# A change to a kernel

A Trainium2 kernel in raw Bass. Each change is traced through the code before it is run; then its result is given, and at the end why.

## The inputs

From the reference program:

~~~python
D_MODEL = 2048
BATCH = 1
SEQ = 256
DEPTH = 2
N_MIXERS = 2
HEAD_DIM = 128
FOX_HEADS = D_MODEL // HEAD_DIM
DIFF_HEADS = D_MODEL // (2 * HEAD_DIM)
D_FF = 256 * ((8 * D_MODEL // 3 + 255) // 256)
CONV_WIDTH = 3
NUM_BUCKETS = 32
MAX_DISTANCE = 128
Q_BLOCK = 128
NORM_EPS = 1e-6
SUBLN_EPS = 1e-5
N_FOX = (DEPTH + 1) // 2
N_DIFF = DEPTH // 2
kernel_name = "hybrid_fox_diffattn_convffn"
_drawn_inputs = setup_inputs
def setup_inputs(seed: int = 0) -> dict:
    key = jax.random.key(seed)
    ks = jax.random.split(key, 20)
    n = jax.random.normal
    D, F = D_MODEL, D_FF
    return {
        "x": n(ks[0], (BATCH, SEQ, D), jnp.float32),
        "attn_norm": 1.0 + 0.02 * n(ks[1], (DEPTH, D), jnp.float32),
        "ffn_norm": 1.0 + 0.02 * n(ks[2], (DEPTH, D), jnp.float32),
        "final_norm": 1.0 + 0.02 * n(ks[3], (D,), jnp.float32),
        "fox_w_in": n(ks[4], (N_FOX, D, 4 * D + FOX_HEADS), jnp.float32) * D ** -0.5,
        "fox_b_f": jax.random.uniform(ks[5], (N_FOX, FOX_HEADS), jnp.float32, 1.0, 4.0),
        "fox_qk_norm": 1.0 + 0.02 * n(ks[6], (N_FOX, 2, HEAD_DIM), jnp.float32),
        "fox_w_out": n(ks[7], (N_FOX, D, D), jnp.float32) * D ** -0.5,
        "diff_w_in": n(ks[8], (N_DIFF, D, 3 * D), jnp.float32) * D ** -0.5,
        "diff_lambda": 0.1 * n(ks[9], (N_DIFF, 4, HEAD_DIM), jnp.float32),
        "diff_subln": 1.0 + 0.02 * n(ks[10], (N_DIFF, 2 * HEAD_DIM), jnp.float32),
        "diff_w_out": n(ks[11], (N_DIFF, D, D), jnp.float32) * D ** -0.5,
        "rel_bias": 0.5 * n(ks[12], (NUM_BUCKETS, DIFF_HEADS, 2), jnp.float32),
        "ffn_w_in": n(ks[13], (DEPTH, D, 2 * F), jnp.float32) * D ** -0.5,
        "ffn_conv_w": n(ks[14], (DEPTH, CONV_WIDTH, F), jnp.float32) * CONV_WIDTH ** -0.5,
        "ffn_conv_b": 0.02 * n(ks[15], (DEPTH, F), jnp.float32),
        "ffn_w_out": n(ks[16], (DEPTH, F, D), jnp.float32) * F ** -0.5,
    }
def setup_inputs(seed=0):
    import zlib
    import numpy as np
    out = dict(_drawn_inputs(seed))
    spreads = {}
    factors = {'attn_norm': 2.865,
     'final_norm': 2.94,
     'fox_qk_norm': 8.0,
     'diff_subln': 5.34,
     'ffn_conv_b': 3.455}
    for name, (base, spread) in spreads.items():
        noise = np.random.default_rng([zlib.crc32(name.encode()), seed]).standard_normal(out[name].shape)
        drawn = base * np.exp(spread * noise) if base else spread * noise
        out[name] = __import__('jax').numpy.asarray(drawn.astype(out[name].dtype))
    for name, factor in factors.items():
        out[name] = (out[name] * factor).astype(out[name].dtype)
    return out
~~~

## The kernel

This version passes the check below. Parts that the changes do not touch are left out, as marked.

~~~python
import math
from contextlib import ExitStack
import numpy as np
import concourse.bass as bass
import concourse.mybir as mybir
F32 = mybir.dt.float32
F32R = mybir.dt.float32r
ALU = mybir.AluOpType
ACT = mybir.ActivationFunctionType
AX = mybir.AxisListType
P = 128
SEQ = 256
TT = SEQ // P
D = 2048
DC = D // P
# ... lines 16 to 20 left out
DEPTH = 2
BLOCK = 256
UK = 4
RING = 4
PAIRS = D // BLOCK
D_SIZES = [UK] * (DC // UK)
OUT_UNITS = 12
F_SIZES = [UK] * (FC - 3 * OUT_UNITS) + [UK - 1] * (UK * OUT_UNITS - FC)
UD = len(D_SIZES)
assert sum(F_SIZES) == FC and len(F_SIZES) == OUT_UNITS and UD == RING and OUT_UNITS % RING == 0
SCORES = SEQ + P
NORM_EPS = 1e-6
SUBLN_EPS = 1e-5
MASKED = -1e30
SCALE = P ** -0.5
# ... lines 36 to 38 left out
FOX_UNITS, DIFF_UNITS, GU_UNITS = 4 * UD, 3 * UD, 2 * UD
U_FOX = 0
U_FOX_OUT = U_FOX + PAIRS * FOX_UNITS
U_GU = [U_FOX_OUT + PAIRS * UD]
U_DOWN = [U_GU[0] + FFN_BLOCKS * GU_UNITS]
U_DIFF = U_DOWN[0] + PAIRS * OUT_UNITS
U_DIFF_OUT = U_DIFF + PAIRS * DIFF_UNITS
# ... lines 46 to 48 left out
B_FOX = 0
B_DIFF = B_FOX + 4 * PAIRS
B_ALL = B_DIFF + 3 * PAIRS
V_ATTN, V_FFN, V_FINAL, V_QK, V_SUBLN, V_LAM = 0, 2 * DC, 4 * DC, 5 * DC, 5 * DC + 2, 5 * DC + 4
# ... lines 53 to 70 left out
def trunk(nc, x, attn_norm, ffn_norm, final_norm, fox_w_in, fox_b_f, fox_qk_norm, fox_w_out, diff_w_in, diff_lambda,
# ... lines 72 to 75 left out
    def sb(name, shape, dtype=F32, at=None):
        size = 4 * int(np.prod(shape[1:]))
        if at is None:
            at = top[0]
            top[0] += (size + 31) // 32 * 32
        return nc.alloc_sbuf_tensor_at(name, shape, dtype, offset=at)
# ... lines 82 to 87 left out
    w_hi = sb("w_hi", [P, RING, UK, BLOCK], F32R)
    w_lo = sb("w_lo", [P, RING, UK, BLOCK], F32R)
# ... lines 90 to 92 left out
    rstd = sb("rstd", [P, SEQ])
    rstd_col = sb("rstd_col", [P, TT])
# ... lines 95 to 101 stand in the diff
    region = top[0]
# ... lines 103 to 105 left out
    x_rows = sb("x_rows", [P, TT, D])
# ... lines 107 to 111 left out
    head_rstd = sb("head_rstd", [P, 2, SEQ])
# ... lines 113 to 136 left out
    hidden_hi = sb("hidden_hi", [P, FC, SEQ], F32R)
# ... lines 138 to 144 stand in the diff
    final_g = sb("final_g", [P, 2, SEQ], at=tokens_at + 4 * DC * SEQ)
# ... lines 146 to 149 left out
    sum_ps = pb("sum_ps", [P, 512])
    out_ps = pb("out_ps", [P, 512])
    line_dram = nc.dram_tensor("line_dram", [HEADS, LINE], F32, kind="Internal")
    def sem(name):
        return ctx.enter_context(nc.semaphore(name))
    landed = [sem(f"landed{s}") for s in range(RING)]
    hi_ready = sem("hi_ready")
    lo_ready = sem("lo_ready")
    multiplied = sem("multiplied")
    drained = sem("drained")
    rows_landed = sem("rows_landed")
    x_landed = sem("x_landed")
    misc_landed = sem("misc_landed")
    const_ready = sem("const_ready")
# ... lines 164 to 167 left out
    x_updated = sem("x_updated")
    squared = sem("squared")
    sum_updated = sem("sum_updated")
# ... lines 171 to 178 stand in the diff
    lam_prod = sem("lam_prod")
# ... lines 180 to 196 left out
    q_squared = sem("q_squared")
# ... lines 198 to 207 stand in the diff
    gate_step = sem("gate_step")
# ... lines 209 to 220 left out
    attended_done = sem("attended_done")
# ... lines 222 to 228 stand in the diff
    pad_zero = sem("pad_zero")
# ... lines 230 to 235 left out
    product = sem("product")
# ... lines 237 to 243 left out
    stored = sem("stored")
# ... lines 245 to 250 stand in the diff
            src = weights.rearrange("(k p) n -> p k n", p=P)
            sp.dma_start(raw[:, s, 0:nk, :], src[:, k0:k0 + nk, bass.ds(column, BLOCK)]).then_inc(landed[s], 16)
# ... lines 253 to 276 left out
        sp.wait_ge(final_done, 1)
        sp.dma_start(out[0, P:SEQ, :], token_major[:, 1, :]).then_inc(stored, 16)
        sp.wait_ge(stored, 32)
    @block.gpsimd
    def _(pool):
# ... lines 282 to 290 stand in the diff
        pool.memset(heads_lo[:, :, 0:P].bitcast(F32), 0.0).then_inc(f_zero, 1)
        pool.wait_ge(const_base, 2)
        pool.affine_select(out=identity[:, :], in_=identity[:, :], compare_op=ALU.not_equal, fill=1.0, base=0,
                           pattern=[[-1, P]], channel_multiplier=1).then_inc(const_ready, 1)
        diagonals = mask[:, P:3 * P].rearrange("p (t k) -> p t k", t=2)
        pool.affine_select(out=diagonals, in_=diagonals, compare_op=ALU.is_ge, fill=MASKED, base=0,
                           pattern=[[0, 2], [-1, P]], channel_multiplier=1).then_inc(const_ready, 1)
# ... lines 298 to 307 left out
            load_bias(h)
# ... lines 309 to 315 stand in the diff
            for m in range(2):
# ... lines 317 to 322 left out
            mm.then_inc(multiplied, 1)
        def unit_tokens(const, i, stride, k0, nk, last_k, bank):
            s = const % RING
            pe.wait_ge(lo_ready, RING + const + 1 + i * stride)
# ... lines 327 to 333 left out
            mm.then_inc(multiplied, 1)
        def norm_sums(stage):
            pe.wait_ge(sum_updated, (PAIRS + 1) * (stage + 1))
            for m in range(2):
                mm = pe.matmul(sum_ps[:, 0:SEQ], ones[:, :], square_sum[:, m, :], start=(m == 0), stop=(m == 1))
            mm.then_inc(sums_ready, 1)
        def norm_column(stage, n):
            pe.wait_ge(rstd_ready, stage + 1)
            for t in range(TT):
                mm = pe.matmul(out_ps[:, t:t + 1], rstd[0:1, t * P:(t + 1) * P], ones[0:1, 0:1], start=True, stop=True)
            mm.then_inc(col_ready, 1)
        pe.wait_ge(rows_landed, 16 * 13)
        for v in range(VTILES):
            mm = pe.transpose(acc[1][:, 0, v * VROWS:(v + 1) * VROWS], vector_rows[0:VROWS, v, :],
# ... lines 348 to 354 stand in the diff
                for t in range(TT):
# ... lines 356 to 361 stand in the diff
        pe.wait_ge(rel_one, 1)
        pe.matmul(out_ps[0:HEADS, 0:LINE], rel[:, :], table[:, :], start=True, stop=True).then_inc(line_mult, 1)
        def fox_scores(p):
            pe.wait_ge(q_ready, p + 1)
            pe.wait_ge(k_ready, p + 1)
# ... lines 367 to 374 left out
        def turn_probs(p, n, heads):
            pe.wait_ge(probs_done, p + 1 + n)
            for j in range(heads):
                for o, c in ((0, SEQ), (P, 0), (2 * P, P)):
                    mm = pe.transpose(score_ps[:, j, o:o + P], probs[:, j, c:c + P], identity[:, :])
            mm.then_inc(probs_turned, 1)
# ... lines 381 to 389 left out
        def fox_pair(i, first):
            u = U_FOX
            if not first:
# ... lines 393 to 398 stand in the diff
                unit_features(u + j, i, FOX_UNITS, UK * j, UK, DC - 1, in_hi, in_lo, 0)
# ... lines 400 to 405 left out
            for j in range(UD):
# ... lines 407 to 409 left out
                if j == 0:
# ... lines 411 to 419 left out
                    else:
# ... lines 421 to 426 stand in the diff
                    attend(i - 1, 0, 2)
            for j in range(UD):
                if j == 0:
                    pe.wait_ge(drained, B_FOX + 4 * i + 1)
# ... lines 431 to 436 stand in the diff
                if j == 0:
# ... lines 438 to 444 left out
                    mm.then_inc(f_t, 1)
# ... lines 446 to 452 stand in the diff
                        if j == 0 and first:
                            pe.wait_ge(drained, blocks_drained)
                        elif j == 0:
                            pe.wait_ge(x_updated, PAIRS * stage + 2 * i + b - 1)
# ... lines 457 to 462 stand in the diff
                        unit_features(u + b * UD + j, i, 2 * UD, UK * j, UK, DC - 1, heads_hi, heads_lo, b)
            two_blocks(0, True)
# ... lines 465 to 474 stand in the diff
                for g in range(2):
                    for j in range(UD):
                        if j == 0 and first:
                            pe.wait_ge(x_updated, PAIRS * stage + PAIRS - 1 + g)
                        elif j == 0:
                            pe.wait_ge((g_ready, up_ready)[g], FFN_BLOCKS * layer + i)
                        if first and g == 0:
                            pe.wait_ge(in_ready, PAIRS * stage + 2 * j + 2)
# ... lines 483 to 488 left out
            def two_blocks(i, last):
                for b in range(2):
                    k = 0
                    for j, nk in enumerate(F_SIZES):
                        if j == 0 and isinstance(i, int):
                            pe.wait_ge((g_ready, up_ready)[b], FFN_BLOCKS * (layer + 1))
                        elif j == 0:
                            pe.wait_ge(x_updated, PAIRS * (stage + 1) + 2 * i + b - 1)
# ... lines 497 to 529 left out
        def diff_head(i, first):
# ... lines 531 to 533 left out
            for j in range(UD):
                if j == 0 and first:
                    pe.wait_ge(x_updated, PAIRS * 2 + PAIRS - 1)
                elif j == 0:
                    pe.wait_ge(drained, B_DIFF + 3 * i)
# ... lines 539 to 546 left out
            for j in range(UD):
                if j == 0 and first:
                    pe.wait_ge(x_updated, PAIRS * 2 + PAIRS)
                elif j == 0:
                    pe.wait_ge(drained, B_DIFF + 3 * i - 1)
# ... lines 552 to 554 left out
            for j in range(UD):
                if j == 0:
                    pe.wait_ge(drained, B_DIFF + 3 * i + 1)
                unit_tokens(u + 8 + j, i, DIFF_UNITS, UK * j, UK, DC - 1, 0)
                if j == 0 and not first:
                    subln_sums(i - 1)
        diff_head(0, True)
# ... lines 562 to 572 stand in the diff
        pe.wait_ge(final_copied, PAIRS)
# ... lines 574 to 580 stand in the diff
                      ffn_norm.rearrange("l (c p) -> (l c) p", p=P)).then_inc(rows_landed, 16)
# ... lines 582 to 594 left out
        act.dma_start(f_raw[:, :, :],
                      fox_w_in[0].rearrange("(k p) n -> p k n", p=P)[:, :, 4 * D:4 * D + HEADS]).then_inc(misc_landed, 16)
# ... lines 597 to 599 left out
        def split(const, i, stride, nk):
            s = const % RING
# ... lines 602 to 613 stand in the diff
            act.activation(squares[:, :, :], residual[:, bass.ds(2 * b, 2), :], ACT.Square).then_inc(squared, 1)
            for m in range(2):
# ... lines 616 to 622 stand in the diff
        for b in range(PAIRS):
            residual_pair(0, b, V_ATTN)
        act.wait_ge(lam_sum, 1)
        act.activation(small[:, 2:4], acc[1][:, 1, 0:2], ACT.Exp).then_inc(lam_exp, 1)
# ... lines 627 to 629 left out
        def exponents(p, n):
            act.wait_ge(max_done, p + 1 + n)
            for j in range(2):
                act.activation(expd[:, j, 0:SEQ], logits[:, j, 0:SEQ], ACT.Exp, bias=neg_max[:, j:j + 1],
                               accum_out=exp_sum[:, j:j + 1])
                ins = act.activation(expd[:, j, SEQ:SCORES], logits[:, j, SEQ:SCORES], ACT.Exp,
                                     bias=neg_max[:, 2 + j:3 + j], accum_out=exp_sum[:, 2 + j:3 + j])
            ins.then_inc(exp_done, 1)
        def copy_probs(p, n, heads):
            act.wait_ge(probs_turned, p + 1 + n)
            act.activation(probs_t[:, 0:heads, :], score_ps[:, 0:heads, 0:SCORES], ACT.Copy).then_inc(probs_t_ready, 1)
# ... lines 641 to 658 stand in the diff
                    act.activation(squares[:, :, :], q_raw[:, :, :], ACT.Square).then_inc(q_squared, 1)
                if j == 5 and not first:
                    copy_probs(i - 1, 0, 2)
# ... lines 662 to 668 stand in the diff
                if j == 9:
                    if first:
# ... lines 671 to 673 left out
                        act.activation(f_work[:, 2, :], f_work[:, 1, :], ACT.Exp, scale=-1.0).then_inc(f_act, 1)
                        act.wait_ge(f_act, 2)
                        act.activation(f_work[:, 1, :], f_work[:, 2, :], ACT.Ln, bias=1.0).then_inc(f_act, 1)
                    else:
# ... lines 678 to 684 stand in the diff
        fox_pair(0, True)
        with act.Fori(1, PAIRS) as i:
            fox_pair(i, False)
        def attention_out(u, stage, g_column, first_extra):
            def two_blocks(i, first):
                for b in range(2):
                    for j in range(UD):
                        split(u + RING + b * UD + j, i, 2 * UD, UK)
                        if first and b == 0:
                            first_extra(j)
                    residual_pair(stage, 2 * i + b, g_column)
            two_blocks(0, True)
            with act.Fori(1, PAIRS // 2) as i:
                two_blocks(i, False)
# ... lines 699 to 706 stand in the diff
            stage = 1 + 2 * layer
            n0 = FFN_BLOCKS * layer
            def hidden_block(i, first):
                for j in range(GU_UNITS):
                    split(U_GU[layer] + RING + j, i, GU_UNITS, UK)
# ... lines 712 to 714 left out
                    if j == 4:
                        act.wait_ge(g_ready, n0 + 1 + i)
                        for m in range(2):
                            ins = act.activation(conv[:, m, :], g_pad[:, m, 0:SEQ], ACT.Copy,
                                                 scale=vectors[:, bass.ds(2 * i + (v_conv(layer, 0) + m), 1)])
                        ins.then_inc(tap0, 1)
# ... lines 721 to 727 stand in the diff
                act.activation(hidden_hi[:, bass.ds(2 * i, 2), :], up[:, :, :], ACT.Copy).then_inc(hidden_hi_ready, 1)
# ... lines 729 to 749 left out
        def final_pair(n):
            act.wait_ge(x_updated, PAIRS * 4 + 1 + n)
            act.wait_ge(sum_updated, (PAIRS + 1) * 4 + 1 + n)
            act.activation(squares[:, :, :], residual[:, bass.ds(2 * n, 2), :], ACT.Square).then_inc(squared, 1)
            act.wait_ge(final_copied, n) if not isinstance(n, int) or n > 0 else None
            for m in range(2):
                ins = act.activation(final_g[:, m, :], residual[:, bass.ds(2 * n + m, 1), :].rearrange("p a t -> p (a t)"),
                                     ACT.Copy, scale=vectors[:, bass.ds(2 * n + (V_FINAL + m), 1)])
            ins.then_inc(final_scaled, 1)
        feed_forward(0)
        def sub_square(p):
# ... lines 761 to 778 stand in the diff
                    if j == 7:
# ... lines 780 to 782 left out
                    if j == 10:
                        heads_part(i - 1, PAIRS)
        diff_head(0, True)
        with act.Fori(1, PAIRS) as i:
            diff_head(i, False)
# ... lines 788 to 795 stand in the diff
        attention_out(U_DIFF_OUT, 3, V_FFN + DC, diff_last)
        feed_forward(1)
        norm(4)
        act.wait_ge(rstd_col_ready, 3)
        act.wait_ge(final_copied, PAIRS)
        act.activation(token_major[:, 0, :], token_major[:, 0, :], ACT.Copy, scale=rstd_col[:, 0:1])\
# ... lines 802 to 805 left out
    def _(dve):
        dve.sem_inc(lo_ready, RING)
        def split(const, i, stride, nk):
            s = const % RING
            dve.wait_ge(hi_ready, const + 1 + i * stride)
            dve.tensor_tensor(w_lo[:, s, 0:nk, :], raw[:, s, 0:nk, :], w_hi[:, s, 0:nk, :].bitcast(F32),
                              ALU.subtract).then_inc(lo_ready, 1)
# ... lines 813 to 820 stand in the diff
               .then_inc(sum_updated, 1)
            if g_column is None:
                return
            dve.wait_ge(in_hi_ready, n + 1 + b)
            dve.wait_ge(x_updated, n + 1 + b)
            for m in range(2):
                chunk = bass.ds(2 * b + m, 1)
                ins = dve.scalar_tensor_tensor(in_lo[:, chunk, :], residual[:, chunk, :],
                                               vectors[:, bass.ds(2 * b + (g_column + m), 1)],
                                               in_hi[:, chunk, :].bitcast(F32), ALU.mult, ALU.subtract)
            ins.then_inc(in_ready, 1)
        def add_block(bank):
            def update(b):
# ... lines 834 to 843 stand in the diff
        def scale_block(dst, bank):
            return dve.tensor_tensor(dst, acc[bank][:, :, 0:SEQ], two_wide(rstd), ALU.mult)
        def drain_values(bank, column_count):
            dve.wait_ge(rstd_col_ready, column_count)
            for t in range(TT):
                ins = dve.tensor_scalar(values[:, t, :], acc[bank][:, t, 0:BLOCK], rstd_col[:, t:t + 1], None, ALU.mult)
            ins.then_inc(drained, 1)
# ... lines 851 to 857 left out
        dve.tensor_tensor(small[:, 0:2], lam[:, :, 0], lam[:, :, 1], ALU.mult).then_inc(lam_prod, 1)
        dve.tensor_scalar(scaled[:, 0:1], vectors[:, V_QK:V_QK + 1], SCALE, None, ALU.mult).then_inc(scaled_ready, 1)
        dve.tensor_scalar(scaled[:, 1:3], vectors[:, V_SUBLN:V_SUBLN + 2], 1.0 - LAMBDA_INIT, None, ALU.mult)\
           .then_inc(scaled_ready, 1)
        def take_x(b):
            dve.wait_ge(x_t, b + 1)
# ... lines 864 to 870 stand in the diff
        dve.tensor_tensor(small[:, 4:5], small[:, 3:4], small[:, 2:3], ALU.subtract).then_inc(lam_step, 1)
# ... lines 872 to 881 left out
        def fox_logits(p):
            dve.wait_ge(scores_done, p + 1)
            dve.wait_ge(c_ready, 2)
            for j in range(2):
                for t, lo, hi in ((1, 0, SEQ), (0, SEQ, SCORES)):
                    c = c_col[:, t, bass.ds(2 * p + j, 1)]
                    ins = dve.scalar_tensor_tensor(logits[:, j, lo:hi], score_ps[:, j, lo:hi], c, mask[:, lo:hi],
                                                   ALU.add, ALU.add)
            ins.then_inc(logits_done, 1)
            maxima(p, 0)
# ... lines 892 to 895 left out
        def fox_probs(p):
            inverse(p, 0)
            for j in range(2):
                for t, lo, hi in ((1, 0, SEQ), (0, SEQ, SCORES)):
                    s = j + 2 * (1 - t)
                    ins = dve.tensor_scalar(probs[:, j, lo:hi], expd[:, j, lo:hi], inv_sum[:, s:s + 1], None, ALU.mult)
            ins.then_inc(probs_done, 1)
        def fox_attended(p):
            dve.wait_ge(attended_ps, p + 1)
            dve.wait_ge(gate_ready, p + 1)
            dve.tensor_tensor(attended[:, :, :], out_ps[:, :].rearrange("p (m t) -> p m t", m=2), gate_sig[:, :, :],
                              ALU.mult).then_inc(attended_done, 1)
        def heads_part(p, n):
            dve.wait_ge(heads_hi_ready, p + 1 + n)
# ... lines 910 to 927 stand in the diff
                    if first:
                        dve.wait_ge(f_mult, 1)
                        dve.tensor_tensor(f_work[:, 3, :], out_ps[0:HEADS, 0:SEQ], rstd[0:HEADS, :], ALU.mult)\
                           .then_inc(f_step, 1)
                        dve.wait_ge(f_step, 1)
                        dve.tensor_scalar(f_work[:, 0, :], f_work[:, 3, :], small[0:HEADS, 8:9], None, ALU.add)\
# ... lines 934 to 940 stand in the diff
                    heads_part(i - 1, 0)
                if j == 10 and first:
# ... lines 943 to 949 left out
                    dve.tensor_tensor_scan(f_work[:, 3, :], f_work[:, 0, :], f_work[:, 2, :], 0.0, ALU.mult, ALU.add)\
# ... lines 951 to 957 stand in the diff
                    if first:
                        dve.wait_ge(f_step, 5)
                        dve.scalar_tensor_tensor(
                            neg_c[:, :, :], f_work[:, 3, :][:, None, :].to_broadcast((HEADS, HEADS, SEQ)), -1.0,
                            identity[0:HEADS, 0:HEADS][:, :, None].to_broadcast((HEADS, HEADS, SEQ)),
                            ALU.mult, ALU.mult).then_inc(c_ready, 1)
# ... lines 964 to 967 left out
                    dve.tensor_scalar(gate_exp[:, :, :], gate_exp[:, :, :], 1.0, None, ALU.add).then_inc(gate_step, 1)
                    dve.wait_ge(gate_step, i + 1)
                    dve.reciprocal(gate_sig[:, :, :], gate_exp[:, :, :]).then_inc(gate_ready, 1)
                if j == 15:
                    drain_values(1, 1)
        fox_pair(0, True)
        with dve.Fori(1, PAIRS) as i:
# ... lines 975 to 980 stand in the diff
                        if first and b == 0:
                            first_extra(j)
                    dve.wait_ge(multiplied, RING + u + (b + 1) * UD + i * (2 * UD))
                    residual_pair(stage, 2 * i + b, g_column, add_block(b))
            two_blocks(0, True)
# ... lines 986 to 995 stand in the diff
        def feed_forward(layer):
            stage = 1 + 2 * layer
# ... lines 998 to 1000 left out
            def hidden_block(i, first):
                for j in range(GU_UNITS):
# ... lines 1003 to 1007 left out
                    if j == 5:
                        dve.wait_ge(tap0, n0 + 1 + i)
                        for tap, done in ((1, tap1), (2, tap2)):
                            for m in range(2):
                                ins = dve.scalar_tensor_tensor(
                                    conv[:, m, :], g_pad[:, m, tap:tap + SEQ],
                                    vectors[:, bass.ds(2 * i + (v_conv(layer, tap) + m), 1)], conv[:, m, :],
                                    ALU.mult, ALU.add)
                            ins.then_inc(done, 1)
                            if tap == 1:
                                dve.wait_ge(tap1, n0 + 1 + i)
                    if j == 7:
# ... lines 1020 to 1026 stand in the diff
                   .then_inc(hidden_ready, 1)
# ... lines 1028 to 1030 left out
            def two_blocks(i, last):
                for b in range(2):
# ... lines 1033 to 1041 left out
                    dve.wait_ge(multiplied, RING + U_DOWN[layer] + (b + 1) * OUT_UNITS + i * (2 * OUT_UNITS))
                    g_column = V_ATTN + DC * (layer + 1) if layer < DEPTH - 1 else None
# ... lines 1044 to 1057 left out
        def diff_logits(p):
            dve.wait_ge(scores_done, PAIRS + 1 + p)
            dve.wait_ge(bias_landed, 16 + 16 * p)
            for j in range(2):
                for lo, hi in ((0, SEQ), (SEQ, SCORES)):
                    ins = dve.scalar_tensor_tensor(logits[:, j, lo:hi], score_ps[:, j, lo:hi], SCALE,
                                                   bias_tile[:, j, hi - lo - 1::-1], ALU.mult, ALU.add)
            ins.then_inc(logits_done, 1)
            maxima(p, PAIRS)
        def diff_probs(p):
            inverse(p, PAIRS)
            dve.tensor_scalar(inv_lam[:, :], inv_sum[:, :], small[:, 5:6], None, ALU.mult).then_inc(lam_scaled, 1)
            dve.wait_ge(lam_scaled, p + 1)
            ranges = ((0, SEQ, 0), (SEQ, SCORES, 2))
            for lo, hi, s in ranges:
                ins = dve.tensor_scalar(probs[:, 1, lo:hi], expd[:, 1, lo:hi], inv_lam[:, s + 1:s + 2], None, ALU.mult)
            ins.then_inc(probs_part, 1)
            dve.wait_ge(probs_part, p + 1)
            for lo, hi, s in ranges:
                ins = dve.scalar_tensor_tensor(probs[:, 0, lo:hi], expd[:, 0, lo:hi], inv_sum[:, s:s + 1],
                                               probs[:, 1, lo:hi], ALU.mult, ALU.add)
            ins.then_inc(probs_done, 1)
# ... lines 1080 to 1101 stand in the diff
                        norm_column(2)
                    scale_block(q_raw[:, :, :], 0).then_inc(drained, 1)
                if j == 7:
# ... lines 1105 to 1128 stand in the diff
        dve.tensor_scalar(token_major[:, 1, :], token_major[:, 1, :], rstd_col[:, 1:2], None, ALU.mult)\
# ... lines 1130 to 1146 left out
~~~

## The check

Each version is built for the chip and then run in the instruction-level simulator with its race detector on. The run must end, and the outputs must be finite and agree with the reference within bounds. A version can fail by a data race, a semaphore race, a deadlock, NaN or inf, wrong values, a read of memory that it has not written, or a refusal by the build. The simulator fills memory that was never written with NaN and refuses most reads of bytes that still belong to an earlier tile.

## Change 1, to the kernel above

~~~diff
--- before.py
+++ after.py
@@ -95,7 +95,8 @@
     square_sum = sb("square_sum", [P, 2, SEQ])
     squares = sb("squares", [P, 2, SEQ])
     logs = sb("logs", [P, 2, SEQ])
-    eps = sb("eps", [P, 2])
+    guess = sb("guess", [P, 2, SEQ])
+    mean_sq = sb("mean_sq", [P, 2, SEQ])
     small = sb("small", [P, 32])
     scaled = sb("scaled", [P, 4])
     bias_tile = sb("bias_tile", [P, 2, SEQ])
@@ -138,7 +139,6 @@
     hidden_lo = sb("hidden_lo", [P, FC, SEQ], F32R)
     g_pad = sb("g_pad", [P, 2, SEQ + 2])
     conv = sb("conv", [P, 2, SEQ])
-    gelu = sb("gelu", [P, 2, SEQ])
     up = sb("up", [P, 2, SEQ])
     region_top = max(attention_top, top[0])
     assert region_top <= nc.sbuf_usable_end, (region_top, nc.sbuf_usable_end)
@@ -171,8 +171,12 @@
     in_hi_ready = sem("in_hi_ready")
     in_ready = sem("in_ready")
     sums_ready = sem("sums_ready")
-    logs_ready = sem("logs_ready")
+    def norm_sems(kind):
+        return {step: sem(f"{kind}_{step}") for step in ("log", "guess", "guess_sq", "mean", "half")}
+    token_norm, q_norm_sems, k_norm_sems, sub_norm_sems = (norm_sems(x) for x in ("token", "q", "k", "sub"))
     rstd_ready = sem("rstd_ready")
+    q_rstd = sem("q_rstd")
+    k_rstd = sem("k_rstd")
     col_ready = sem("col_ready")
     rstd_col_ready = sem("rstd_col_ready")
     scaled_ready = sem("scaled_ready")
@@ -198,10 +202,6 @@
     k_squared = sem("k_squared")
     q_sums = sem("q_sums")
     k_sums = sem("k_sums")
-    q_logs = sem("q_logs")
-    k_logs = sem("k_logs")
-    q_rstd = sem("q_rstd")
-    k_rstd = sem("k_rstd")
     q_ready = sem("q_ready")
     k_ready = sem("k_ready")
     gate_exped = sem("gate_exped")
@@ -222,7 +222,6 @@
     sub_copied = sem("sub_copied")
     sub_squared = sem("sub_squared")
     sub_sums = sem("sub_sums")
-    sub_logs = sem("sub_logs")
     sub_rstd = sem("sub_rstd")
     heads_hi_ready = sem("heads_hi_ready")
     heads_ready = sem("heads_ready")
@@ -245,6 +244,7 @@
     block = ctx.enter_context(nc.Block())
     @block.sync
     def _(sp):
+        sp.dma_start(x_rows[:, :, :], x[0].rearrange("(t p) d -> p t d", p=P)).then_inc(x_landed, 16)
         def load(const, i, stride, weights, k0, nk, column):
             s = const % RING
             sp.wait_ge(lo_ready, const + i * stride + 1)
@@ -282,9 +282,7 @@
         pool.memset(identity[:, :], 0.0).then_inc(const_base, 1)
         pool.memset(mask[:, :], 0.0).then_inc(const_base, 1)
         pool.memset(ones[:, :], 1.0).then_inc(const_ready, 1)
-        pool.memset(eps[:, 0:1], NORM_EPS).then_inc(const_ready, 1)
-        pool.memset(eps[:, 1:2], SUBLN_EPS).then_inc(const_ready, 1)
-        pool.wait_ge(const_ready, 3)
+        pool.wait_ge(const_ready, 1)
         pool.memset(rel[BUCKETS:BUCKETS + 1, :], 1.0).then_inc(rel_one, 1)
         pool.wait_ge(rel_one, 1)
         pool.memset(heads_hi[:, :, 0:P].bitcast(F32), 0.0).then_inc(f_zero, 1)
@@ -309,7 +307,7 @@
     @block.tensor
     def _(pe):
         pe.sem_inc(multiplied, RING)
-        pe.wait_ge(const_ready, 5)
+        pe.wait_ge(const_ready, 3)
         def unit_features(const, i, stride, k0, nk, last_k, x_hi, x_lo, bank):
             s = const % RING
             pe.wait_ge(lo_ready, RING + const + 1 + i * stride)
@@ -348,7 +346,7 @@
                               identity[0:VROWS, 0:VROWS])
         mm.then_inc(vectors_t, 1)
         pe.wait_ge(x_landed, 16)
-        for b in range(PAIRS):
+        def turn_x(b):
             if b >= 2:
                 pe.wait_ge(x_updated, b - 1)
             for m in range(2):
@@ -356,6 +354,8 @@
                     mm = pe.transpose(score_ps[:, b % 2, m * SEQ + t * P:m * SEQ + (t + 1) * P],
                                       x_rows[:, t, (2 * b + m) * P:(2 * b + m + 1) * P], identity[:, :])
             mm.then_inc(x_t, 1)
+        turn_x(0)
+        turn_x(1)
         pe.wait_ge(lam_prod, 1)
         pe.matmul(acc[1][:, 1, 0:2], ones[:, :], small[:, 0:2], start=True, stop=True).then_inc(lam_sum, 1)
         pe.wait_ge(misc_landed, 48)
@@ -393,6 +393,9 @@
                 fox_scores(i - 1)
             for j in range(UD):
                 if first:
+                    if j < UD - 1:
+                        turn_x(2 * j + 2)
+                        turn_x(2 * j + 3)
                     pe.wait_ge(in_ready, 2 * j + 2)
                 elif j == 0:
                     pe.wait_ge(drained, B_FOX + 4 * i - 1)
@@ -421,6 +424,8 @@
                         turn_probs(i - 1, 0, 2)
                 if j == 1:
                     pe.wait_ge(q_squared, i + 1)
+                    if not first:
+                        pe.wait_ge(k_ready, i)
                     pe.matmul(sum_ps[:, :], ones[:, :], squares[:, :, :].rearrange("p m t -> p (m t)"),
                               start=True, stop=True).then_inc(q_sums, 1)
                 if j == 2 and not first:
@@ -431,6 +436,7 @@
                 unit_features(u + 8 + j, i, FOX_UNITS, UK * j, UK, DC - 1, in_hi, in_lo, 0)
                 if j == 1:
                     pe.wait_ge(k_squared, i + 1)
+                    pe.wait_ge(q_ready, i + 1)
                     pe.matmul(sum_ps[:, :], ones[:, :], squares[:, :, :].rearrange("p m t -> p (m t)"),
                               start=True, stop=True).then_inc(k_sums, 1)
             for j in range(UD):
@@ -446,7 +452,7 @@
         fox_pair(0, True)
         with pe.Fori(1, PAIRS) as i:
             fox_pair(i, False)
-        def attention_out(u, blocks_drained, in0, stage, last_pair):
+        def attention_out(u, blocks_drained, in0, stage, turned, last_pair):
             def two_blocks(i, first):
                 for b in range(2):
                     for j in range(UD):
@@ -457,6 +463,8 @@
                         if first and b == 0:
                             if j == 0:
                                 pe.wait_ge(heads_ready, in0 + PAIRS - 1)
+                            if j == 2:
+                                turn_probs(PAIRS - 1, in0, turned)
                             if j == UD - 1:
                                 last_pair()
                                 pe.wait_ge(heads_ready, in0 + PAIRS)
@@ -465,10 +473,9 @@
             with pe.Fori(1, PAIRS // 2) as i:
                 two_blocks(i, False)
         def fox_last():
-            turn_probs(PAIRS - 1, 0, 2)
             attend(PAIRS - 1, 0, 2)
         fox_scores(PAIRS - 1)
-        attention_out(U_FOX_OUT, B_DIFF, 0, 1, fox_last)
+        attention_out(U_FOX_OUT, B_DIFF, 0, 1, 2, fox_last)
         def feed_forward(layer):
             stage = 1 + 2 * layer
             def hidden_block(i, first):
@@ -562,11 +569,10 @@
         with pe.Fori(1, PAIRS) as i:
             diff_head(i, False)
         def diff_last():
-            turn_probs(PAIRS - 1, PAIRS, 1)
             attend(PAIRS - 1, PAIRS, 1)
             subln_sums(PAIRS - 1)
         diff_scores(PAIRS - 1)
-        attention_out(U_DIFF_OUT, B_ALL, PAIRS, 3, diff_last)
+        attention_out(U_DIFF_OUT, B_ALL, PAIRS, 3, 1, diff_last)
         feed_forward(1)
         final_turn(PAIRS - 1)
         norm_sums(4)
@@ -574,7 +580,6 @@
         norm_column(4, 2)
     @block.scalar
     def _(act):
-        act.dma_start(x_rows[:, :, :], x[0].rearrange("(t p) d -> p t d", p=P)).then_inc(x_landed, 16)
         act.dma_start(vector_rows[V_ATTN:V_ATTN + 2 * DC, 0, :],
                       attn_norm.rearrange("l (c p) -> (l c) p", p=P)).then_inc(rows_landed, 16)
         act.dma_start(vector_rows[V_FFN:V_FFN + 2 * DC, 0, :],
@@ -602,12 +607,16 @@
             act.wait_ge(landed[s], 16 * (const // RING + 1) + i * (16 * stride // RING))
             act.wait_ge(multiplied, const + 1 + i * stride)
             act.activation(w_hi[:, s, 0:nk, :], raw[:, s, 0:nk, :], ACT.Copy).then_inc(hi_ready, 1)
+        def guess_rstd(sems, count, wide):
+            log, first, mean = (t[:, 0:wide, :] for t in (logs, guess, mean_sq))
+            act.wait_ge(sems["mean"], count)
+            act.activation(log, mean, ACT.Ln).then_inc(sems["log"], 1)
+            act.wait_ge(sems["log"], count)
+            act.activation(first, log, ACT.Exp, scale=-0.5).then_inc(sems["guess"], 1)
+            act.wait_ge(sems["guess"], count)
+            act.activation(log, first, ACT.Square).then_inc(sems["guess_sq"], 1)
         def norm(stage):
-            act.wait_ge(sums_ready, stage + 1)
-            act.activation(logs[:, 0, :], sum_ps[:, 0:SEQ], ACT.Ln, bias=eps[:, 0:1], scale=1.0 / D)\
-               .then_inc(logs_ready, 1)
-            act.wait_ge(logs_ready, stage + 1)
-            act.activation(rstd[:, :], logs[:, 0, :], ACT.Exp, scale=-0.5).then_inc(rstd_ready, 1)
+            guess_rstd(token_norm, stage + 1, 1)
         def residual_pair(stage, b, g_column):
             act.wait_ge(x_updated, PAIRS * stage + 1 + b)
             act.wait_ge(sum_updated, (PAIRS + 1) * stage + 1 + b)
@@ -616,7 +625,7 @@
                 ins = act.activation(in_hi[:, bass.ds(2 * b + m, 1), :], residual[:, bass.ds(2 * b + m, 1), :],
                                      ACT.Copy, scale=vectors[:, bass.ds(2 * b + (g_column + m), 1)])
             ins.then_inc(in_hi_ready, 1)
-        act.wait_ge(const_ready, 5)
+        act.wait_ge(const_ready, 3)
         for j in range(RING):
             split(j, 0, 0, UK)
         act.wait_ge(vectors_ready, 1)
@@ -641,18 +650,12 @@
         def heads_part(p, n):
             act.wait_ge(attended_done, p + 1 + n)
             act.activation(heads_hi[:, bass.ds(2 * p, 2), :], attended[:, :, :], ACT.Copy).then_inc(heads_hi_ready, 1)
-        def head_norm(i, sums, logs_sem, rstd_sem):
-            act.wait_ge(sums, i + 1)
-            act.activation(logs[:, :, :], sum_ps[:, :].rearrange("p (m t) -> p m t", m=2), ACT.Ln, bias=eps[:, 0:1],
-                           scale=1.0 / P).then_inc(logs_sem, 1)
-            act.wait_ge(logs_sem, i + 1)
-            act.activation(head_rstd[:, :, :], logs[:, :, :], ACT.Exp, scale=-0.5).then_inc(rstd_sem, 1)
         def fox_pair(i, first):
             for j in range(FOX_UNITS):
                 split(U_FOX + RING + j, i, FOX_UNITS, UK)
                 if first and j == 3:
                     norm(0)
-                if j == 1 and not first:
+                if j == 0 and not first:
                     exponents(i - 1, 0)
                 if j == 4:
                     act.wait_ge(drained, B_FOX + 1 + 4 * i)
@@ -662,7 +665,7 @@
                 if j == 6:
                     if not first:
                         act.wait_ge(k_ready, i)
-                    head_norm(i, q_sums, q_logs, q_rstd)
+                    guess_rstd(q_norm_sems, i + 1, 2)
                 if j == 8:
                     act.wait_ge(drained, B_FOX + 2 + 4 * i)
                     act.activation(squares[:, :, :], k_raw[:, :, :], ACT.Square).then_inc(k_squared, 1)
@@ -678,7 +681,7 @@
                         heads_part(i - 1, 0)
                 if j == 10:
                     act.wait_ge(q_ready, i + 1)
-                    head_norm(i, k_sums, k_logs, k_rstd)
+                    guess_rstd(k_norm_sems, i + 1, 2)
                 if j == 12:
                     act.wait_ge(drained, B_FOX + 3 + 4 * i)
                     act.activation(gate_exp[:, :, :], gate[:, :, :], ACT.Exp, scale=-1.0).then_inc(gate_exped, 1)
@@ -699,8 +702,9 @@
         def fox_last(j):
             if j == 0:
                 exponents(PAIRS - 1, 0)
+            if j == 1:
+                copy_probs(PAIRS - 1, 0, 2)
             if j == 2:
-                copy_probs(PAIRS - 1, 0, 2)
                 heads_part(PAIRS - 1, 0)
         attention_out(U_FOX_OUT, 1, V_FFN, fox_last)
         def feed_forward(layer):
@@ -721,7 +725,7 @@
                     if j == 6:
                         act.wait_ge(tap2, n0 + 1 + i)
                         for m in range(2):
-                            ins = act.activation(gelu[:, m, :], conv[:, m, :], ACT.Gelu,
+                            ins = act.activation(conv[:, m, :], conv[:, m, :], ACT.Gelu,
                                                  bias=vectors[:, bass.ds(2 * i + (v_conv(layer, 3) + m), 1)])
                         ins.then_inc(gelu_done, 1)
                 act.wait_ge(product, n0 + 1 + i)
@@ -761,18 +765,14 @@
             act.wait_ge(sub_copied, p + 1)
             act.activation(squares[:, :, :], attended[:, :, :], ACT.Square).then_inc(sub_squared, 1)
         def sub_norm(p):
-            act.wait_ge(sub_sums, p + 1)
-            act.activation(logs[:, 0, :], sum_ps[:, 0:SEQ], ACT.Ln, bias=eps[:, 1:2], scale=1.0 / (2 * P))\
-               .then_inc(sub_logs, 1)
-            act.wait_ge(sub_logs, p + 1)
-            act.activation(head_rstd[:, 0, :], logs[:, 0, :], ACT.Exp, scale=-0.5).then_inc(sub_rstd, 1)
+            guess_rstd(sub_norm_sems, p + 1, 1)
         def diff_head(i, first):
             for j in range(DIFF_UNITS):
                 split(U_DIFF + RING + j, i, DIFF_UNITS, UK)
                 if first and j == 3:
                     norm(2)
                 if not first:
-                    if j == 1:
+                    if j == 0:
                         exponents(i - 1, PAIRS)
                     if j == 4:
                         copy_probs(i - 1, PAIRS, 1)
@@ -788,8 +788,9 @@
         def diff_last(j):
             if j == 0:
                 exponents(PAIRS - 1, PAIRS)
+            if j == 1:
+                copy_probs(PAIRS - 1, PAIRS, 1)
             if j == 2:
-                copy_probs(PAIRS - 1, PAIRS, 1)
                 sub_square(PAIRS - 1)
                 sub_norm(PAIRS - 1)
                 heads_part(PAIRS - 1, PAIRS)
@@ -813,8 +814,10 @@
         def two_wide(row):
             return row[:, None, :].to_broadcast((P, 2, SEQ))
         def residual_pair(stage, b, g_column, update):
+            update(b).then_inc(x_updated, 1)
+            finish_pair(stage, b, g_column)
+        def finish_pair(stage, b, g_column):
             n = PAIRS * stage
-            update(b).then_inc(x_updated, 1)
             dve.wait_ge(squared, n + 1 + b)
             dve.wait_ge(sum_updated, (PAIRS + 1) * stage + 1 + b)
             dve.tensor_tensor(square_sum[:, :, :], square_sum[:, :, :], squares[:, :, :], ALU.add)\
@@ -834,10 +837,22 @@
                 pair = residual[:, bass.ds(2 * b, 2), :]
                 return dve.tensor_tensor(pair, pair, acc[bank][:, :, 0:SEQ], ALU.add)
             return update
+        def take_mean(sems, wide, n, epsilon):
+            sums = sum_ps[:, 0:wide * SEQ].rearrange("p (m t) -> p m t", m=wide)
+            dve.tensor_scalar(mean_sq[:, 0:wide, :], sums, 1.0 / n, epsilon, ALU.mult, ALU.add)\
+               .then_inc(sems["mean"], 1)
+        def finish_rstd(sems, count, dst, wide, done):
+            sq, mean, first = (t[:, 0:wide, :] for t in (logs, mean_sq, guess))
+            dve.wait_ge(sems["guess_sq"], count)
+            dve.scalar_tensor_tensor(mean, sq, -0.5, mean, ALU.mult, ALU.mult).then_inc(sems["half"], 1)
+            dve.wait_ge(sems["half"], count)
+            dve.scalar_tensor_tensor(dst, mean, 1.5, first, ALU.add, ALU.mult).then_inc(done, 1)
+            dve.wait_ge(done, count)
         def norm(stage):
             dve.wait_ge(sums_ready, stage + 1)
             dve.memset(square_sum[:, :, :], 0.0).then_inc(sum_updated, 1)
-            dve.wait_ge(rstd_ready, stage + 1)
+            take_mean(token_norm, 1, D, NORM_EPS)
+            finish_rstd(token_norm, stage + 1, rstd[:, None, :], 1, rstd_ready)
         def norm_column(n):
             dve.wait_ge(col_ready, n)
             dve.tensor_copy(rstd_col[:, :], out_ps[:, 0:TT]).then_inc(rstd_col_ready, 1)
@@ -864,7 +879,10 @@
             return dve.tensor_copy(residual[:, 2 * b:2 * b + 2, :],
                                    score_ps[:, b % 2, :].rearrange("p (m t) -> p m t", m=2))
         for b in range(PAIRS):
-            residual_pair(0, b, V_ATTN, take_x)
+            take_x(b).then_inc(x_updated, 1)
+            if b > 0:
+                finish_pair(0, b - 1, V_ATTN)
+        finish_pair(0, PAIRS - 1, V_ATTN)
         dve.wait_ge(line_mult, 1)
         dve.tensor_copy(lines[:, :], out_ps[0:HEADS, 0:LINE]).then_inc(line_ready, 1)
         dve.wait_ge(lam_exp, 1)
@@ -910,18 +928,23 @@
             dve.tensor_tensor(heads_lo[:, bass.ds(2 * p, 2), :], attended[:, :, :],
                               heads_hi[:, bass.ds(2 * p, 2), :].bitcast(F32), ALU.subtract).then_inc(heads_ready, 1)
         def fox_pair(i, first):
+            if not first:
+                fox_logits(i - 1)
             for j in range(FOX_UNITS):
                 split(U_FOX + RING + j, i, FOX_UNITS, UK)
-                if not first:
-                    if j == 0:
-                        fox_logits(i - 1)
-                    if j == 2:
-                        fox_probs(i - 1)
+                if j == 2 and not first:
+                    fox_probs(i - 1)
                 if j == 3:
                     if first:
                         norm(0)
                         norm_column(1)
                     scale_block(q_raw[:, :, :], 0).then_inc(drained, 1)
+                if j == 6:
+                    dve.wait_ge(q_sums, i + 1)
+                    take_mean(q_norm_sems, 2, P, NORM_EPS)
+                if j == 10:
+                    dve.wait_ge(k_sums, i + 1)
+                    take_mean(k_norm_sems, 2, P, NORM_EPS)
                 if j == 7:
                     scale_block(k_raw[:, :, :], 1).then_inc(drained, 1)
                 if j == 8:
@@ -934,7 +957,7 @@
                            .then_inc(f_abs, 1)
                     else:
                         fox_attended(i - 1)
-                    dve.wait_ge(q_rstd, i + 1)
+                    finish_rstd(q_norm_sems, i + 1, head_rstd[:, :, :], 2, q_rstd)
                     dve.scalar_tensor_tensor(q_norm[:, :, :], q_raw[:, :, :], scaled[:, 0:1], head_rstd[:, :, :],
                                              ALU.mult, ALU.mult).then_inc(q_ready, 1)
                 if j == 9 and not first:
@@ -951,7 +974,7 @@
                        .then_inc(f_step, 1)
                 if j == 11:
                     scale_block(gate[:, :, :], 0).then_inc(drained, 1)
-                    dve.wait_ge(k_rstd, i + 1)
+                    finish_rstd(k_norm_sems, i + 1, head_rstd[:, :, :], 2, k_rstd)
                     dve.scalar_tensor_tensor(k_norm[:, :, :], k_raw[:, :, :], vectors[:, V_QK + 1:V_QK + 2],
                                              head_rstd[:, :, :], ALU.mult, ALU.mult).then_inc(k_ready, 1)
                 if j == 13:
@@ -975,6 +998,8 @@
             fox_pair(i, False)
         def attention_out(u, stage, g_column, first_extra):
             def two_blocks(i, first):
+                if first:
+                    first_extra(None)
                 for b in range(2):
                     for j in range(UD):
                         split(u + RING + b * UD + j, i, 2 * UD, UK)
@@ -986,10 +1011,11 @@
             with dve.Fori(1, PAIRS // 2) as i:
                 two_blocks(i, False)
         def fox_last(j):
+            if j is None:
+                fox_logits(PAIRS - 1)
             if j == 0:
-                fox_logits(PAIRS - 1)
+                fox_probs(PAIRS - 1)
             if j == 2:
-                fox_probs(PAIRS - 1)
                 fox_attended(PAIRS - 1)
                 heads_part(PAIRS - 1, 0)
         attention_out(U_FOX_OUT, 1, V_FFN, fox_last)
@@ -1020,7 +1046,7 @@
                         scale_block(up[:, :, :], 1).then_inc(up_ready, 1)
                         dve.wait_ge(gelu_done, n0 + 1 + i)
                         dve.wait_ge(up_ready, n0 + 1 + i)
-                        dve.tensor_tensor(up[:, :, :], up[:, :, :], gelu[:, :, :], ALU.mult).then_inc(product, 1)
+                        dve.tensor_tensor(up[:, :, :], up[:, :, :], conv[:, :, :], ALU.mult).then_inc(product, 1)
                 dve.wait_ge(hidden_hi_ready, n0 + 1 + i)
                 dve.tensor_tensor(hidden_lo[:, bass.ds(2 * i, 2), :], up[:, :, :],
                                   hidden_hi[:, bass.ds(2 * i, 2), :].bitcast(F32), ALU.subtract)\
@@ -1080,22 +1106,30 @@
         def diff_copy(p):
             dve.wait_ge(attended_ps, PAIRS + 1 + p)
             dve.tensor_copy(attended[:, :, :], out_ps[:, :].rearrange("p (m t) -> p m t", m=2)).then_inc(sub_copied, 1)
+        def diff_mean(p):
+            dve.wait_ge(sub_sums, p + 1)
+            take_mean(sub_norm_sems, 1, 2 * P, SUBLN_EPS)
         def diff_subln(p):
-            dve.wait_ge(sub_rstd, p + 1)
+            finish_rstd(sub_norm_sems, p + 1, head_rstd[:, 0:1, :], 1, sub_rstd)
             for m in range(2):
                 ins = dve.scalar_tensor_tensor(attended[:, m, :], attended[:, m, :], scaled[:, 1 + m:2 + m],
                                                head_rstd[:, 0, :], ALU.mult, ALU.mult)
             ins.then_inc(attended_done, 1)
         def diff_head(i, first):
+            if not first:
+                diff_logits(i - 1)
             for j in range(DIFF_UNITS):
+                if j == 11:
+                    dve.wait_ge(multiplied, RING + U_DIFF + DIFF_UNITS + DIFF_UNITS * i)
+                    drain_values(0, 2)
                 split(U_DIFF + RING + j, i, DIFF_UNITS, UK)
                 if not first:
-                    if j == 0:
-                        diff_logits(i - 1)
-                    if j == 2:
+                    if j == 1:
                         diff_probs(i - 1)
                     if j == 6:
                         diff_copy(i - 1)
+                    if j == 9:
+                        diff_mean(i - 1)
                 if j == 3:
                     if first:
                         norm(2)
@@ -1105,24 +1139,25 @@
                     scale_block(k_raw[:, :, :], 1).then_inc(drained, 1)
                 if j == 10 and not first:
                     diff_subln(i - 1)
-                if j == 11:
-                    drain_values(0, 2)
-                    if not first:
-                        heads_part(i - 1, PAIRS)
+                if j == 11 and not first:
+                    heads_part(i - 1, PAIRS)
         diff_head(0, True)
         with dve.Fori(1, PAIRS) as i:
             diff_head(i, False)
         def diff_last(j):
+            if j is None:
+                diff_logits(PAIRS - 1)
             if j == 0:
-                diff_logits(PAIRS - 1)
+                diff_probs(PAIRS - 1)
             if j == 2:
-                diff_probs(PAIRS - 1)
                 diff_copy(PAIRS - 1)
+                diff_mean(PAIRS - 1)
                 diff_subln(PAIRS - 1)
                 heads_part(PAIRS - 1, PAIRS)
         attention_out(U_DIFF_OUT, 3, V_FFN + DC, diff_last)
         feed_forward(1)
         final_copy(PAIRS - 1)
+        norm(4)
         norm_column(3)
         dve.wait_ge(rstd_col_ready, 3)
         dve.wait_ge(final_copied, PAIRS)
~~~

### Trace

1. Hunks in order.
   - SBUF: `eps` goes; `guess` and `mean_sq` (2048 B each) come; `gelu` goes.
   - Semaphores: four sets of five, `log/guess/guess_sq/mean/half`, replace the `*_logs` ones.
   - SP now issues the `x_rows` load. `const_ready` counts to 3.
   - PE: `turn_x` is a function, with pairs 2..7 moved into the first fox pair. New waits on `k_ready` and `q_ready` precede writes of `sum_ps`. `turn_probs` of the last pair moves to j == 2.
   - ACT: `guess_rstd` replaces the Ln/Exp norms. `exponents` moves to j == 0, the last `copy_probs` to j == 1. Gelu writes `conv` in place.
   - DVE: `finish_pair`, `take_mean` and `finish_rstd` are added. Logits come before the loops; `drain_values` in `diff_head` comes before split 11; `norm(4)` is new.

2. Arithmetic. `take_mean` gives m = sum/n + eps. ACT writes y = exp(-0.5 ln m), then y² into `logs`. DVE forms -0.5·y²·m in `mean_sq`, then (that + 1.5)·y. This is one Newton step for 1/sqrt(m), with n = D, P and 2P, and the old epsilons. DVE and ACT may both use PSUM and SBUF, so the operands are legal. `logs`, `guess` and `mean_sq` are written before each read, and the waits on log, guess, guess_sq, half and done stand between dependent instructions.

3. Can one norm overwrite another's `logs` or `guess`? ACT begins with `act.wait_ge(sems["mean"], count)`. DVE increments that only after its previous `finish_rstd`, which ends in `dve.wait_ge(done, count)`. All earlier DVE reads are therefore complete. `mean_sq` is rewritten only after the earlier `guess_sq`, which follows the ACT Ln that read it. Closed for all four sets.

4. `sum_ps` is now read by DVE. In fox pair i, PE writes q sums after `k_ready >= i`, and k sums after `q_ready >= i+1`; both come after the preceding DVE mean. For i = 0, q sums follow `q_squared`, which follows `drained`, which follows DVE `norm(0)`. For subln sums, `sub_squared` follows `sub_copied`, which DVE issues after `diff_mean(p-1)` and its finish. No bank overlap remains.

5. Does fox deadlock at the new mean? ACT after split 6 waits mean; DVE after its split 6 waits `q_sums`, then supplies it. PE issues q sums around unit 5, and split 6 already needs unit 6 multiplied. At j == 8 DVE waits `guess_sq`, which ACT gave at j == 6. PE waits `q_ready` after unit 9, whose weights were split at j == 5, and DVE gives it at j == 8 after unit 8. At j == 10 the k mean follows unit 10, after the k sums. The order is satisfiable for i = 0, 3 and 7.

6. Prologue. PE does `turn_x(0)` and `(1)`, the lambda and line matmuls, then in fox j = 0 turns 2 and 3 (needing `x_updated` 1 and 2) and waits `in_ready` 2. DVE order is take 0, take 1, finish 0, take 2, finish 1. Take 2 needs `x_t` 3, already issued. At j = 1, turns 4 and 5 need 3 and 4; `in_ready` 4 needs finish 3, after take 4. At j = 2, turns 6 and 7 allow `in_ready` 6; j = 3 waits 8, from the final `finish_pair`. No cycle. Bank b % 2 is rewritten after `x_updated >= b-1`, the read of pair b-2.

7. `x_rows` lives longer now. Could a tile sharing its bytes be written early? The region lines are left out. Within the first fox pair the printed attention writes start with `q_raw` at j == 3, after split 3, hence after unit 3, which PE issues after turn 7. DVE's `lines` copy also follows every take. `out_ps` is rewritten by the column matmul only after `rstd_ready`, behind that copy. Closed as far as printed.

8. `const_ready`: one memset plus two `affine_select` gives 3; PE and ACT wait 3; Pool waits 1 before its next steps. A DVE wait, if any, is among lines left out.

9. Logits before the loop. `fox_logits(i-1)` waits `scores_done`; PE issues `fox_scores(i-1)` before unit 0 of pair i, and all units of pair i-1 were split already. ACT `exponents` after split 0 then meets `max_done`. DVE probabilities follow at j == 2, or j == 1 in diff. Closed.

10. Last pair: units 0 and 1 run, ACT split 0 then exponents, DVE split 0 then probs. PE at j == 2 transposes after `probs_done`. ACT split 1 needs only unit 1, then copies. PE runs unit 2, then `last_pair()` at j == 3 attends. DVE and ACT at j == 2 finish the heads, and PE waits `heads_ready` 8. In diff, ACT `sub_square` feeds `subln_sums`, DVE `diff_mean`, ACT `sub_norm`, DVE `diff_subln`, without a cycle. `first_extra(None)` calls only the logits.

11. `drain_values(0, 2)` precedes split 11. It waits `RING + U_DIFF + 12 + 12i`, which PE reaches after unit 11; units 8..11 were split at j = 4..7. For i = 0 that is all twelve units, for i = 7 unit 95. Bank 0 is complete and PE alone increments. In the body, `diff_mean` at j == 9 follows subln sums issued after unit 8. ACT's `sub_norm` index is in left-out lines; index 9, or 10 ahead of `heads_part`, orders it.

12. Gelu in place: `gelu_done` precedes the DVE product; ACT waits `product` before the next block's tap0. Closed. `norm(4)` supplies the mean that ACT's `norm(4)` needs after `sums_ready` 5; its extra memset increment makes `sum_updated` 46, which no printed wait needs.

13. Space. The base grows 4096 - 32 = 4064 B; the FFN side loses 2048, net 2016. Estimated from printed and inferred tiles: ring 49152, residual and inputs 49152, small tables about 17824, FFN 90112 + 2080 + 4096, about 212416 against about 208 KiB, as the Trainium skill's SBUF page gives. Some tiles are left out, so the total cannot be formed; dropping `gelu` fits a sized change.

14. Forecast: a pass. The riskiest new access is ACT's rewrite of the shared `logs`, closed by `act.wait_ge(sems["mean"], count)`. The residual risks are the tight space and the left-out ACT indices.

Verdict before the run: it passes the check (chance of passing: 73 in 100).

### Result

The version passed the check.

## Why change 1 passed

A near version failed with a data race:

~~~text
PsumBankConflict: PSUM bank conflict (core 0): DVE READ(sum_ps) and the earlier Activation READ(sum_ps) both use PSUM bank 6, partitions 0-31, and nothing orders them: the earlier instruction is Activation instruction #51 and engine DVE is only synchronized with Activation instructions through #50.
Prior Instruction I-6854 : ACT Activation wait:S[sums_ready]>=1 out=[dt.float32@logs_63_set:[[512, 128], [1, 256]]] in=[dt.float32@sum_ps_set:[[512, 128], [1, 256]], dt.float32@eps_66_set:[[2, 128], [1, 1]], 0.00048828125, 0] func=ActivationFunctionType.Ln  update:S[token_log]++1
[cut]
~~~

From that version to this one (the hunks that bear on the fault; 14 others are left out):

~~~diff
--- before.py
+++ after.py
@@ -611,9 +608,8 @@
             act.wait_ge(multiplied, const + 1 + i * stride)
             act.activation(w_hi[:, s, 0:nk, :], raw[:, s, 0:nk, :], ACT.Copy).then_inc(hi_ready, 1)
-        def guess_rstd(sems, count, wide, n, eps_column):
-            log, first = (t[:, 0:wide, :] for t in (logs, guess))
-            sums = sum_ps[:, 0:wide * SEQ].rearrange("p (m t) -> p m t", m=wide)
-            act.activation(log, sums, ACT.Ln, bias=eps[:, eps_column:eps_column + 1], scale=1.0 / n)\
-               .then_inc(sems["log"], 1)
+        def guess_rstd(sems, count, wide):
+            log, first, mean = (t[:, 0:wide, :] for t in (logs, guess, mean_sq))
+            act.wait_ge(sems["mean"], count)
+            act.activation(log, mean, ACT.Ln).then_inc(sems["log"], 1)
             act.wait_ge(sems["log"], count)
             act.activation(first, log, ACT.Exp, scale=-0.5).then_inc(sems["guess"], 1)
@@ -621,6 +617,5 @@
             act.activation(log, first, ACT.Square).then_inc(sems["guess_sq"], 1)
         def norm(stage):
-            act.wait_ge(sums_ready, stage + 1)
-            guess_rstd(token_norm, stage + 1, 1, D, 0)
+            guess_rstd(token_norm, stage + 1, 1)
         def residual_pair(stage, b, g_column):
             act.wait_ge(x_updated, PAIRS * stage + 1 + b)
@@ -847,10 +838,11 @@
                 return dve.tensor_tensor(pair, pair, acc[bank][:, :, 0:SEQ], ALU.add)
             return update
-        def finish_rstd(sems, count, dst, wide, n, epsilon, done):
+        def take_mean(sems, wide, n, epsilon):
+            sums = sum_ps[:, 0:wide * SEQ].rearrange("p (m t) -> p m t", m=wide)
+            dve.tensor_scalar(mean_sq[:, 0:wide, :], sums, 1.0 / n, epsilon, ALU.mult, ALU.add)\
+               .then_inc(sems["mean"], 1)
+        def finish_rstd(sems, count, dst, wide, done):
             sq, mean, first = (t[:, 0:wide, :] for t in (logs, mean_sq, guess))
-            sums = sum_ps[:, 0:wide * SEQ].rearrange("p (m t) -> p m t", m=wide)
-            dve.tensor_scalar(mean, sums, 1.0 / n, epsilon, ALU.mult, ALU.add).then_inc(sems["mean"], 1)
             dve.wait_ge(sems["guess_sq"], count)
-            dve.wait_ge(sems["mean"], count)
             dve.scalar_tensor_tensor(mean, sq, -0.5, mean, ALU.mult, ALU.mult).then_inc(sems["half"], 1)
             dve.wait_ge(sems["half"], count)
@@ -860,5 +852,6 @@
             dve.wait_ge(sums_ready, stage + 1)
             dve.memset(square_sum[:, :, :], 0.0).then_inc(sum_updated, 1)
-            finish_rstd(token_norm, stage + 1, rstd[:, None, :], 1, D, NORM_EPS, rstd_ready)
+            take_mean(token_norm, 1, D, NORM_EPS)
+            finish_rstd(token_norm, stage + 1, rstd[:, None, :], 1, rstd_ready)
         def norm_column(n):
             dve.wait_ge(col_ready, n)
~~~

The easiest place to break is PSUM bank 6, `sum_ps`, which holds the squared sums that both norm engines need. In this version only DVE reads it for the norms, in `take_mean`. ACT never touches it there: `act.wait_ge(sems["mean"], count)` comes first, and Ln then reads `mean_sq` in SBUF.

The near version shows what that split prevents. There ACT's Ln read `sum_ps` after `act.wait_ge(sums_ready, stage + 1)`, and DVE's `norm` waited the same `sums_ready` before `finish_rstd` read `sum_ps` for its mean. One PE increment released both, with no edge between them. The message names ACT's Ln, I-6854, waiting `S[sums_ready]>=1`. The DVE instruction is cut, so `finish_rstd`'s `tensor_scalar` is the likely partner. Before the change ACT alone read the bank for the norms.

The deciding rule is that two engines may not use one bank and quadrant unordered, two reads included. It comes from the message, and the Trainium skill's PSUM page agrees: read against read raises PSUM_COLLISION.

Later PE writes of the bank wait as well: k sums wait `q_ready`, and from the second fox pair on q sums wait `k_ready`, both behind the DVE read.

On a chip. No chip run of this version is shown, and a pass in the simulator leaves that open.

The trace in hindsight. The forecast was right. Steps 3 and 4 decided it: `sum_ps` read by DVE, PE's rewrites held behind it, and ACT held by `sems["mean"]`. Neither step says outright that ACT's read of the bank is gone, which is what the near version's failure turns on; step 14 named `logs` as the riskiest access instead. Recounted: net growth 2016 bytes, `sum_updated` 46, 96 units at i = 7, `const_ready` 3. Step 13's 17824 bytes of small tables was a guess, and steps 7, 8 and 11 leaned on left-out lines; the pass settles those doubts for the build and the simulator.

To carry over. When a second engine is given a part of a computation that starts from a PSUM bank, check whether both engines now read that bank after the same semaphore; two reads need an order too.
